# A change to a kernel

A Trainium2 kernel in raw Bass. Each change is traced through the code before it is run; then its result is given, and at the end why.

## The inputs

From the reference program:

~~~python
D_MODEL = 1024
BATCH = 1
SEQ = 512
DEPTH = 1
DEC_BATCH = 8
DEC_SEQ = 1
PAST_LEN = 4096
PAGE_SIZE = 128
HEAD_DIM = 64
NSA_HEADS = 8
NSA_KV_HEADS = 2
NSA_GROUP = NSA_HEADS // NSA_KV_HEADS
NSA_WIDTH = NSA_HEADS * HEAD_DIM
CMP_BLOCK = 32
CMP_STRIDE = 16
CMP_UNITS = CMP_BLOCK // CMP_STRIDE
SEL_BLOCK = 64
N_SELECT = 16
WINDOW = 512
DIFF_HEADS = 8
DIFF_QK_DIM = 32
DIFF_V_DIM = 2 * DIFF_QK_DIM
DIFF_WIDTH = DIFF_HEADS * DIFF_V_DIM
MIX_WIDTH = NSA_WIDTH + DIFF_WIDTH
KV_COLS = 2 * NSA_KV_HEADS * HEAD_DIM
DIFF_QK_COLS = DIFF_HEADS * 2 * DIFF_QK_DIM
PROJ_COLS = NSA_WIDTH + 3 * KV_COLS + 3 * NSA_HEADS + NSA_WIDTH + 2 * DIFF_QK_COLS + 2 * DIFF_WIDTH
ROPE_THETA = 500000.0
ROT_FRACTION = 4
Q_BLOCK = 128
NSA_Q_BLOCK = 64
NORM_EPS = 1e-6
NEG_INF = -1e30
FORCE_SCORE = 1e9
kernel_name = 'hymba_nsa_diffattn_decode_step'
~~~

The reference program's inputs, by name, type and shape:

~~~text
x_prompt: float32 [1, 512, 1024]
x_sample: float32 [8, 1, 1024]
cache_nsa_cmp_kv: float32 [1, 320, 128, 2, 2, 64]
cache_nsa_sel_kv: float32 [1, 320, 128, 2, 2, 64]
cache_diff_k: float32 [1, 320, 128, 8, 2, 32]
cache_diff_v: float32 [1, 320, 128, 8, 64]
state_nsa_win_kv: float32 [1, 8, 512, 2, 2, 64]
page_table: int32 [8, 32]
norm_w: float32 [1, 1024]
w_in: float32 [1, 1024, 3864]
nsa_q_norm: float32 [1, 64]
nsa_kc_norm: float32 [1, 64]
nsa_ks_norm: float32 [1, 64]
nsa_kw_norm: float32 [1, 64]
cmp_pos_k: float32 [1, 32, 64]
cmp_w1_k: float32 [1, 32, 64, 64]
cmp_w2_k: float32 [1, 64, 64]
cmp_pos_v: float32 [1, 32, 64]
cmp_w1_v: float32 [1, 32, 64, 64]
cmp_w2_v: float32 [1, 64, 64]
diff_q_norm: float32 [1, 32]
diff_k_norm: float32 [1, 32]
lambda_q1: float32 [1, 32]
lambda_k1: float32 [1, 32]
lambda_q2: float32 [1, 32]
lambda_k2: float32 [1, 32]
diff_out_norm: float32 [1, 64]
w_out: float32 [1, 1024, 1024]
~~~

## The kernel

This version passes the check below. Parts that the changes do not touch are left out, as marked.

~~~python
import numpy as np
import concourse.bass as bass
from concourse import mybir
from contextlib import ExitStack
F32 = mybir.dt.float32
I32 = mybir.dt.int32
ALU = mybir.AluOpType
ACT = mybir.ActivationFunctionType
AX = mybir.AxisListType
P = 128
D_MODEL, SEQ, DEC = 1024, 512, 8
PAST, PAGE, N_POOL = 4096, 128, 320
PAGES = PAST // PAGE
HD, NH, NKV, GRP = 64, 8, 2, 4
DH, DQ, DV = 8, 32, 64
KC = D_MODEL // P
TILES = SEQ // P
CHUNK, NCHUNK = 512, 8
COLS = CHUNK * NCHUNK
LP = 8
UNITS = PAST // 16
NCMP = UNITS - 1
P_UNITS = SEQ // 16
P_NCMP = P_UNITS - 1
N_CAND = 62
N_TOP = 13
SP_SLOTS = 8
# ... lines 28 to 31 left out
C_QD, C_KD, C_QN = 0, 512, 1024
C_KS, C_KW, C_VS, C_VW = 1536, 1664, 1792, 1920
# ... lines 34 to 36 left out
CONST_COLS = {}
def const_table():
# ... lines 39 to 79 left out
    add = np.where(cand < N_CAND, 2 * ((cand + 1) % 2) + (bg % 2)[:, None], 0)
# ... lines 81 to 88 left out
        CONST_COLS[name] = (at, a.shape[1])
# ... lines 90 to 92 left out
def laid_out(x):
# ... lines 94 to 107 left out
    w1 = np.stack([x["cmp_w1_k"][0], x["cmp_w1_v"][0]])
# ... lines 109 to 146 left out
def program(nc, src, dst):
    ctx = ExitStack()
    with ctx:
        def sb(name, shape, dt=F32):
# ... lines 151 to 153 left out
        consts = sb("consts", [P, src["consts"].shape[1]])
# ... lines 155 to 164 left out
        q_nsa = sb("q_nsa", [P, DEC, 64])
# ... lines 166 to 169 left out
        o_parts = sb("o_parts", [P, 3, DEC, GRP])
# ... lines 171 to 173 left out
        ones = sb("ones", [P, 1])
# ... lines 175 to 180 left out
        xn = sb("xn", [P, 4096])
        small8 = sb("small8", [P, 2048])
        banks = ctx.enter_context(nc.psum_tensor("banks", [P, 8, 512], F32))
# ... lines 184 to 189 left out
        ident = const("ident")
# ... lines 191 to 198 left out
        w1 = wide[:, 2048:4096].rearrange("p (k h l e) -> p k h l e", k=2, h=2, l=LP)
        hid = small8[:, 1024:1536].rearrange("p (k n) -> p k n", k=2)
        sig = small8[:, 1536:2048].rearrange("p (k n) -> p k n", k=2)
        cmp_pos = small8[:, 1024:1056].rearrange("p (k h l) -> p k h l", k=2, h=2)
# ... lines 203 to 205 left out
        kc_n = xn[:, 0:2048].rearrange("p (b n) -> p b n", b=DEC)
        vc_n = xn[:, 2048:4096].rearrange("p (b n) -> p b n", b=DEC)
        kc_tmp = proj[:, :, C_VD:COLS]
        scores = wide[:, 0:PAST + 1]
        def kc_t(b):
            at = C_ZD + 256 * (b % 2)
            return proj[:, b // 2, at:at + 256]
        p_cmp = xn[0:64, 0:256]
        p_cmp_t = xn[:, 256:384].rearrange("p (n m) -> p n m", n=2)
        group_p = xn[:, 384:640].rearrange("p (n g m) -> p n g m", n=2, g=8)
        group_one = xn[:, 640:672].rearrange("p (n m) -> p n m", n=2)
        imp, mine = xn[:, 672:796], xn[:, 796:804]
        rank, rank2, slot_row = xn[:, 804:812], xn[:, 812:820], xn[:, 820:836]
# ... lines 219 to 224 stand in the diff
        p_sig = spread[:, 128:192].rearrange("p (k n) -> p k n", k=2)
        p_turn = spread[0:32, 192:256].rearrange("p (u h n) -> p u h n", u=2, h=2)
        p_win = small8[0:64, 0:512]
        p_win_t = spread[:, :].rearrange("p (k m) -> p k m", k=4)
# ... lines 229 to 233 left out
        win_kt = xn[:, :].rearrange("p (b n) -> p b n", b=DEC)
        win_v = xn[:, :].rearrange("p (b k n) -> p b k n", b=DEC, k=4)
# ... lines 236 to 238 left out
        p_turned_n = xn[:, :].rearrange("p (c k n) -> p c k n", c=4, k=TILES)
# ... lines 240 to 260 left out
        S = {}
        def s(name):
            if name not in S:
                S[name] = sem(name)
            return S[name]
# ... lines 266 to 285 left out
        def turn_home(name):
            at = {"qd": C_QD, "kd": C_KD, "qn": C_QN, "kv": C_KVC, "ks": C_KS, "kw": C_KW}
# ... lines 288 to 298 left out
            return r, tp, t, kind, P * (t + 1)
        def copies_before(j, b):
# ... lines 301 to 309 stand in the diff
        def sel_step(n, name):
            return n * next(len(at) for at in STEPS.values() if name in at) + step(name)
        def page_dmas(eng, kind, cache, at, to, done):
            _, numbers = nc.values_load_multi_w_load_instructions(
                pages[0:1, bass.ds(at, 4)], engines=[kind], min_val=0, max_val=N_POOL - 1,
                skip_runtime_bounds_check_because="the DMA checks its own address")
            for g, pg in enumerate(numbers):
                rows = cache[bass.ds(pg, 1), :, :].rearrange("o p n -> (o p) n")
                eng.dma_start(to(g), rows).then_inc(done, 16)
# ... lines 319 to 325 left out
        def sel_ranked(eng, kind, q, first, last, done="sel_in"):
            _, blocks = nc.values_load_multi_w_load_instructions(
                ids[0:1, bass.ds(N_TOP * q + first - SEL_FIRST, last - first)], engines=[kind], min_val=0, max_val=N_POOL * 4 - 1,
                skip_runtime_bounds_check_because="the DMA checks its own address")
            for n, at in zip(range(first, last), blocks):
                eng.dma_start(sel_kv[64 * (n % 2):64 * (n % 2) + 64, q % 8, n // 2, :],
                              src["sel_cache"][bass.ds(at, 1), :, :].rearrange("o k n -> (o k) n")).then_inc(s(done), 16)
        def sel_fixed(eng, kind, b, done="sel_in"):
            halves = src["sel_cache"][:, :, :].rearrange("(a h g) k n -> a h k g n", h=2, g=2)
            for t in range(2):
# ... lines 336 to 338 left out
                eng.dma_start(sel_kv[64 * t:64 * t + 64, 2 * (b % 4):2 * (b % 4) + 2, 0, :],
                              halves[bass.ds(at, 1), t, :, :, :].rearrange("o k g n -> (o k) g n")).then_inc(s(done), 16)
# ... lines 341 to 344 left out
        def _(sp):
# ... lines 346 to 366 left out
            sp.dma_start(w1, src["w1"][:, :, :, :, :]).then_inc(s("w1_in"), 16)
            sp.dma_start(cmp_pos, src["cmp_pos"][:, :, :, :]).then_inc(s("w1_in"), 16)
            sp.dma_start(w2[:, :, :], src["w2"][:, :, :]).then_inc(s("w1_in"), 16)
            sp.wait_ge(s("pages_in"), 16)
            load_cmp(sp, mybir.EngineType.SP, 0)
            sp.dma_start(consts[:, :], src["consts"][:, :]).then_inc(s("consts_in"), 16)
# ... lines 373 to 448 left out
        def _(pe):
            mm, tr = nc.tensor.matmul, nc.tensor.transpose
# ... lines 451 to 469 left out
            def first_layer(b):
                if b == 1:
                    pe.wait_ge(s("cmp_in_ring"), 16 * PAGES)
                else:
                    pe.wait_ge(s("cmp_in"), 16 * PAGES * max(b, 1))
                if b > 0:
                    pe.wait_ge(s("hid_ready"), b)
                rows = cmp_home[int(b == 1)].rearrange("p t (g k h l n) -> p k h l t g n", g=8, k=2, h=2, l=LP)
                for kv in range(2):
                    for lp in range(LP):
                        for half in range(2):
                            for g in range(2):
                                to = banks[64 * g:64 * g + 64, kv, 1 - half:1 - half + UNITS].rearrange("p (t b n) -> p t b n", t=TILES, b=8)
                                last = mm(to, w1[:, kv, half, lp, :], rows[:, kv, g, lp, :, :, :], start=lp + half == 0,
                                          stop=lp == LP - 1 and half == 1, tile_position=(0, 64 * g), skip_group_check=True)
                last.then_inc(s("pre_ready"), 1)
# ... lines 486 to 494 left out
            def tile(n):
# ... lines 496 to 499 left out
                for k in range(KC):
                    last = mm(banks[:, 3 + n % 2, 0:width(c)], xt[:, k, P * t:P * t + P], w_ring[:, c % 2, k, 0:width(c)],
                              start=k == 0, stop=k == KC - 1)
                last.then_inc(s("proj_ready"), 1)
            def k_step(n):
# ... lines 505 to 510 left out
                    pe.wait_ge(s("q_placed"), 1)
                for j in range(4):
                    last = mm(banks[32 * j:32 * j + 32, 6 + i % 2, :], q_blk[:, j, b, :],
# ... lines 514 to 519 stand in the diff
                    pe.wait_ge(s("turned_kept"), n - 1)
                if name[:2] == "kc":
                    h = int(name[2:])
                    blocks = [kc_n[:, 2 * h + i // 2, P * (i % 2):P * (i % 2) + P] for i in range(4)]
                else:
                    blocks = [turn_home(name)[:, t, :] for t in range(TILES)]
                for i, of in enumerate(blocks):
                    last = tr(banks[:, n % 2, P * i:P * i + P], of, ident)
# ... lines 528 to 541 stand in the diff
            for j in range(4):
                last = tr(banks[:, 5, 8 * j:8 * j + 8], sample[:, C_QD + P * j:C_QD + P * j + P], ident[0:DEC, 0:DEC])
            last.then_inc(s("new_turned"), 1)
            tile(4)
            first_layer(1)
# ... lines 547 to 551 left out
            for b in range(2, DEC):
                at = K_TURN * (b - 2)
                first_layer(b)
# ... lines 555 to 575 left out
            for i in range(16):
# ... lines 577 to 600 left out
                    pe.wait_ge(s("kc_normed"), 1)
                    for h in range(4):
                        turn_blocks(f"kc{h}")
# ... lines 604 to 611 stand in the diff
                        for j in range(4):
                            last = mm(banks[32 * j:32 * j + 32, 5, 0:1], q_blk[:, j, b, :], k_new[:, j, b:b + 1],
                                      start=b == 0, stop=b == DEC - 1, tile_position=(0, 32 * j))
                    last.then_inc(s("own_scored"), 1)
                if i == 5:
                    pe.wait_ge(s("cmp_vector"), step("cmp_probs"))
                    for nt in range(2):
                        last = tr(banks[:, 2, 256 + 64 * nt:256 + 64 * nt + 64], p_cmp[:, P * nt:P * nt + P], ident[0:64, 0:64])
                    last.then_inc(s("cmp_tensor"), 1)
                    pe.wait_ge(s("normed"), 2)
                    turn_blocks("kd0")
                    turn_blocks("kd1")
                if i == 6:
                    pe.wait_ge(s("cmp_vector"), step("group_probs"))
# ... lines 626 to 641 stand in the diff
                if i == 8:
                    pe.wait_ge(s("turned_kept"), turn_number("kv1") + 1)
                    pe.wait_ge(s("w1_again_in"), 16)
                    pe.wait_ge(s("new_proj_used"), 7)
                    for kv in range(2):
                        for lp in range(LP):
                            for half in range(2):
                                for g in range(2):
                                    at = 256 + 64 * kv + 1 - half
                                    last = mm(banks[64 * g:64 * g + 64, 5, at:at + P_UNITS].rearrange("p (t u) -> p t u", t=TILES),
                                              w1_again[:, 2 * kv + half, HD * lp:HD * lp + HD], p_rows[:, :, :, 16 * kv + 8 * g + lp],
                                              start=lp + half == 0, stop=lp == LP - 1 and half == 1, tile_position=(0, 64 * g),
# ... lines 654 to 658 left out
                if i == 9:
                    pe.wait_ge(s("p_hid"), 1)
                    mm(banks[0:32, 5, 0:P], p_hid[:, 0, :], w2[:, 0, :], start=True, stop=True, tile_position=(0, 0))
                    for r in range(GRP):
                        last = mm(banks[32 * r:32 * r + 32, 5, P:2 * P], p_hid[:, 1, :], w2[:, 1, :], start=True, stop=True,
                                  tile_position=(0, 32 * r))
# ... lines 665 to 667 left out
                if i == 10:
                    pe.wait_ge(s("p_kc_normed"), 1)
                    tr(banks[:, 5, 448:480], p_kc, ident[0:32, 0:32]).then_inc(s("p_kc_turned"), 1)
# ... lines 671 to 678 stand in the diff
                    turn_blocks("kw")
                if i == 12:
                    pe.wait_ge(s("scores_kept"), 8)
                    for t in range(TILES):
                        for r in range(GRP):
                            for g in range(2):
                                last = mm(banks[:, 6 + g, 32 * (4 * t + r):32 * (4 * t + r) + 32],
                                          proj[64 * g:64 * g + 64, t, C_QN + P * r:C_QN + P * r + P], p_kc_t[64 * g:64 * g + 64, :],
                                          start=True, stop=True, tile_position=(64 * g, 0))
# ... lines 688 to 692 left out
                if i == 14:
                    pe.wait_ge(s("win_vector"), step("win_probs"))
                    for kt in range(4):
                        last = tr(banks[:, 2, 64 * kt:64 * kt + 64], p_win[:, P * kt:P * kt + P], ident[0:64, 0:64])
                    last.then_inc(s("win_tensor"), 1)
# ... lines 698 to 707 left out
                    for g in range(PAGES):
                        if g % 8 == 0 and g >= 16:
                            pe.wait_ge(s("probs_kept"), g // 8 - 1)
                        last = mm(banks[:, 6 + (g // 8) % 2, 64 * (g % 8):64 * (g % 8) + 64], scores[:, P * g:P * g + P], d_weights,
# ... lines 712 to 714 left out
                if i == 15:
                    pe.wait_ge(s("new_proj_used"), 8)
                    mm(banks[0:DEC, 5, 0:DH], own_rows, own_weights, start=True, stop=True).then_inc(s("own_weighted"), 1)
                    turn_blocks("z6")
                    turn_blocks("z7")
            def v_step(v):
# ... lines 721 to 724 left out
                for i in range(4):
                    last = mm(banks[32 * i:32 * i + 32, 7, :], probs_t[:, 4 * st + i, 32 * (b // 4):32 * (b // 4) + 32],
                              k_ring[:, st % 4, i, :], start=st == 0, stop=st == 7, tile_position=(0, 32 * i))
                last.then_inc(s("v_used"), 1)
            pe.wait_ge(s("probs_kept"), 4)
            for v in range(V_EARLY):
# ... lines 731 to 740 stand in the diff
                if j >= 2:
                    pe.wait_ge(s("exps"), j - 1)
# ... lines 743 to 750 stand in the diff
                    else:
                        at, q, k, rows = 64 * c, C_QN + P * r, (C_KS, C_KW)[kind - 2], 64
                    last = mm(banks[:, 2 * (j % 2) + c, 0:n].rearrange("p (k n) -> p k n", n=P), proj[at:at + rows, t, q:q + P],
                              proj[at:at + rows, 0:t + 1, k:k + P], start=True, stop=True, tile_position=(at, 0))
                last.then_inc(s("scored"), 1)
            def turn(j):
# ... lines 757 to 762 left out
                for c in range(2):
                    if kind < 2 and c == 1:
                        break
                    for k in range(t + 1):
                        last = tr(banks[:, 4 + (kind if kind < 2 else c), P * k:P * k + P], e_slot(j, c)[:, P * k:P * k + P], ident)
                last.then_inc(s("turned_p"), 1)
            def values(m):
# ... lines 770 to 775 stand in the diff
                keys = 2 * tp + 2
                for k in range(keys):
                    c0 = P if k == keys - 1 else 0
                    for h in range(2):
                        mm(banks[64 * h:64 * h + 64, 6, c0:256], proj[:, k, C_VD + P * r + 64 * h:C_VD + P * r + 64 * h + 64],
                                  p_turned_d(h)[:, k, c0:256], start=k == 0, stop=k == keys - 1, tile_position=(0, 64 * h),
                           skip_group_check=True)
                for br, at in ((0, C_VS), (1, C_VW)):
                    for k in range(keys):
                        c0 = P if k == keys - 1 else 0
                        for g in range(2):
                            mm(banks[64 * g:64 * g + 64, 6, 256 + c0:512], proj[:, k, at + 64 * g:at + 64 * g + 64],
                               p_turned_n[:, 2 * br + g, k, c0:256], start=br + k == 0, stop=False, tile_position=(0, 64 * g),
                               skip_group_check=True)
                for g in range(2):
                    last = mm(banks[64 * g:64 * g + 64, 6, 256:512].rearrange("p (t n) -> p t n", t=2), p_vc_block(r)[:, 64 * g:64 * g + 64],
                              proj[:, 2 * tp:2 * tp + 2, C_KVC + P * g:C_KVC + P * g + P], start=False, stop=True,
                              tile_position=(0, 64 * g), skip_group_check=True)
# ... lines 794 to 808 left out
            def sel_turn_max(n):
                pe.wait_ge(s("sel_vector"), sel_step(n, "sel_row_max"))
                mm(banks[64:65, 6, 0:64], small[0:64, 0:1], ident[0:64, 0:64], start=True, stop=True,
                   tile_position=(0, 64)).then_inc(s("sel_tensor"), 1)
            def sel_turn_back(n):
                pe.wait_ge(s("sel_vector"), sel_step(n, "sel_max_paired"))
                mm(banks[64:128, 6, 64:65], sel_line[0:1, 0:64], ones[0:1, 0:1], start=True, stop=True,
                   tile_position=(0, 64)).then_inc(s("sel_tensor"), 1)
            def sel_sums(n):
                pe.wait_ge(s("sel_exps"), n + 1)
                mm(banks[64:128, 6, 72:73], const("pair")[0:64, 0:64], small[0:64, 2:3], start=True, stop=True,
                   tile_position=(0, 64)).then_inc(s("sel_tensor"), 1)
# ... lines 821 to 825 left out
            def sel_values(n):
                pe.wait_ge(s("sel_vector"), sel_step(n, "sel_probs_kept"))
                pe.wait_ge(s("sel_new_in"), 64 * (n + 1))
                for qh in range(2):
                    for m in range(SP_SLOTS):
                        for i in range(4):
                            last = mm(banks[32 * i:32 * i + 32, 6, 128 + 64 * qh:192 + 64 * qh], p_sel_t[:, m, :],
                                      sel_kv[:, 4 * qh + i, m, 64:128], start=m == 0, stop=m == SP_SLOTS - 1, tile_position=(0, 32 * i))
                last.then_inc(s("sel_tensor"), 1)
            def sel_turn_out(n):
                pe.wait_ge(s("sel_vector"), sel_step(n, "sel_values_kept"))
                for qh in range(2):
                    for g in range(2):
                        own = bass.AP(tensor=consts, offset=CONST_COLS["ident"][0] + 36 * g + 16 * qh,
                                      ap=[[consts.shape[1], P], [72, 2], [1, GRP]])
                        last = mm(banks[64 * g:64 * g + 64, 6, 256 + 8 * qh:264 + 8 * qh], sel_rows[qh], own,
                                  start=True, stop=True, tile_position=(0, 64 * g))
                last.then_inc(s("sel_tensor"), 1)
            for j in range(DUOS + 4):
                for n in range(2):
                    if j == SEL_AT[n] + 5:
# ... lines 847 to 852 stand in the diff
                        pe.wait_ge(s("sel_vector"), sel_step(0 if m == SEL_AT[0] // 8 else 1, "sel_out_kept"))
                    values(m)
# ... lines 855 to 882 left out
            for r in range(GRP):
                pe.wait_ge(s("out_squared"), r + 1)
                mm(banks[:, 4 + r, :], const("blk64"), root(r), start=True, stop=True).then_inc(s("out_summed"), 1)
# ... lines 886 to 903 left out
            pe.wait_ge(s("out_roots"), GRP)
# ... lines 905 to 922 left out
        def _(act):
# ... lines 924 to 952 left out
            def keep_rows(b):
                act.wait_ge(s("rows_ready"), b + 1)
                A(kc_n[:, b, :], banks[:, 2, 0:256], ACT.Copy)
                A(vc_n[:, b, :], banks[:, 2, 256:512], ACT.Copy).then_inc(s("rows_kept"), 1)
            def keep_turn(name):
# ... lines 958 to 963 left out
                elif name[:2] == "kv":
                    act.wait_ge(s("turned"), turn_number("kv1") + 1)
                    act.wait_ge(s("p_cmp_stored"), 16)
                    kv = int(name[2:])
# ... lines 968 to 1011 left out
            for i in range(16):
# ... lines 1013 to 1028 left out
                if i == 4:
                    act.wait_ge(s("cmp_vector"), step("cmp_max"))
# ... lines 1031 to 1059 left out
                if i == 12:
                    act.wait_ge(s("win_vector"), step("win_max"))
# ... lines 1062 to 1097 left out
            def keep_b0(j):
                r, tp, t, kind, n = duo(j)
                act.wait_ge(s("turned_p"), j + 1)
                to = p_turned_d(0) if kind == 0 else p_turned_n[:, 2 * (kind - 2), :, :]
# ... lines 1102 to 1135 left out
        def _(dve):
# ... lines 1137 to 1159 left out
            def norm_heads(of, st, c, tmp, rows, table):
# ... lines 1161 to 1167 left out
                table, half = (table[:, 32:48], 4) if d == DQ else (table[:, 0:32], 8)
# ... lines 1169 to 1191 left out
            V.memset(ones[:, :], 1.0)
            V.memset(eps_col, EPS)
            V.memset(q_nsa[:, :, :], 0.0)
# ... lines 1195 to 1202 left out
            V.tensor_scalar(out_norm, out_norm, 1.0 - LAM_INIT, None, ALU.mult)
            dve.wait_ge(s("x_squared"), 1)
            V.tensor_scalar(x_rs[:, :], x_rs[:, :], 1.0 / D_MODEL, EPS, ALU.mult, ALU.add).then_inc(s("x_means"), 1)
# ... lines 1206 to 1211 stand in the diff
                L(V.tensor_scalar(to, banks[0:DEC, 5, 0:width(c)], rs, None, ALU.mult))
                for i in range(1, 4):
                    last = V.scalar_tensor_tensor(to, banks[32 * i:32 * i + DEC, 5, 0:width(c)], rs, to, ALU.mult, ALU.add)
# ... lines 1215 to 1224 left out
            V.tensor_reduce(small[:, 56:58], lam_work.rearrange("p (a d) -> p a d", a=2), AX.X, ALU.add).then_inc(s("lam_dots"), 1)
# ... lines 1226 to 1239 left out
            def a_hidden(b):
# ... lines 1241 to 1244 left out
                hidden(pre, sig[:, :, 0:NCMP], hid, NCMP).then_inc(s("hid_ready"), 1)
# ... lines 1246 to 1253 left out
            for cc in range(4):
                rows = slice(32 * cc, 32 * cc + 32)
                to = bass.AP(tensor=small8, offset=32 * cc * 2048 + cc, ap=[[2048, 32], [256, 4], [36, 8]])
# ... lines 1257 to 1291 left out
            for g in range(2):
                to = bass.AP(tensor=q_nsa, offset=64 * g * 512 + 4 * g, ap=[[512, 64], [72, 8], [1, 4]])
                V.tensor_copy(to, turned[64 * g:64 * g + 64, 0:4, :].rearrange("p r b -> p b r"))
                for par in range(2):
                    for b0 in range(2):
                        to = bass.AP(tensor=q_sel, offset=64 * par * 512 + 80 * b0 + 40 * g + 4 * par, ap=[[512, 64], [128, 4], [1, 4]])
# ... lines 1298 to 1306 left out
            V.tensor_scalar(kc_stats[:, 0:32], kc_stats[:, 0:32], 1.0 / HD, EPS, ALU.mult, ALU.add).then_inc(s("kc_means"), 1)
# ... lines 1308 to 1336 left out
            dve.wait_ge(s("cmp_tensor"), step("cmp_scored"))
            V.tensor_reduce(small[0:64, 62:63], banks[0:64, 2, 0:NCMP], AX.X, ALU.max, negate=True).then_inc(s("cmp_vector"), 1)
            dve.wait_ge(s("own_scored"), 1)
            V.tensor_copy(scores[:, PAST:PAST + 1], banks[:, 5, 0:1]).then_inc(s("own_read"), 1)
            L(V.memset(p_cmp[:, NCMP:256], 0.0))
# ... lines 1342 to 1348 left out
            L(V.scalar_tensor_tensor(block_row, block_row, 4.0, const("blockadd"), ALU.mult, ALU.add))
            dve.wait_ge(s("cmp_tensor"), step("cmp_probs_turned"))
            L(V.tensor_copy(p_cmp_t, banks[:, 2, 256:384].rearrange("p (n m) -> p n m", n=2)))
            L(V.tensor_reduce(group_one.rearrange("p n m -> p (n m)"), p_cmp_t.rearrange("p n (m r) -> p (n m) r", r=GRP),
                              AX.X, ALU.add))
            V.tensor_copy(group_p, bc(group_one, 8, 2)).then_inc(s("cmp_vector"), 1)
# ... lines 1355 to 1363 stand in the diff
            each = mine.unsqueeze(2).broadcast_to([P, 8, N_CAND])
            at = CONST_COLS["later"][0]
            later = bass.AP(tensor=consts, offset=at, ap=[[consts.shape[1], P], [1, 8], [1, N_CAND]])
            L(V.tensor_tensor(pairs, others, each, ALU.is_gt))
            L(V.tensor_reduce(rank, pairs, AX.X, ALU.add))
            L(V.tensor_tensor(pairs, others, each, ALU.is_equal))
            L(V.tensor_tensor(pairs, pairs, later, ALU.mult))
            L(V.tensor_reduce(rank2, pairs, AX.X, ALU.add))
            L(V.tensor_tensor(rank, rank, rank2, ALU.add))
            L(V.tensor_tensor(chosen, bc(rank, N_TOP, 1), const("slots").unsqueeze(2).broadcast_to([P, N_TOP, 8]), ALU.is_equal))
            L(V.tensor_tensor(chosen, chosen, bc(block_row[:, 0:8], N_TOP, 1), ALU.mult))
            V.tensor_reduce(slot_row[:, 2:15], chosen, AX.X, ALU.add)
            V.tensor_copy(slot_row[:, 0:2], block_row[:, 8:10])
            L(V.tensor_copy(slot_row[:, 15:16], block_row[:, 10:11]))
            for par in range(2):
                one = slot_row.rearrange("p (m t) -> p t m", t=2)[:, par, :]
                last = V.tensor_tensor(spread[:, P * par:P * par + P].rearrange("p (q m) -> p q m", m=SP_SLOTS),
                                       bc(one, 16, 1), const("eye16").unsqueeze(2).broadcast_to([P, 16, SP_SLOTS]), ALU.mult)
# ... lines 1382 to 1385 left out
            dve.wait_ge(s("index_spread"), 1)
            turned_ids = banks[0:1, 2, 0:2 * P].rearrange("p (t q m) -> p t q m", t=2, q=16)
# ... lines 1388 to 1393 stand in the diff
            V.memset(p_hid[:, :, P_NCMP:32], 0.0)
            for r in range(GRP):
                V.memset(p_vc_block(r), 0.0)
            dve.wait_ge(s("p_exps"), 1)
            pre = [banks[:, 5, 257 + 64 * kv:257 + 64 * kv + P_NCMP] for kv in range(2)]
            hidden(pre, p_sig[:, :, 0:P_NCMP], p_hid, P_NCMP).then_inc(s("p_hid"), 1)
            dve.wait_ge(s("win_in"), 16)
            V.tensor_copy(win_kt[:, :, 0], k_new[:, 5, :]).then_inc(s("win_vector"), 1)
# ... lines 1402 to 1404 left out
            for r in range(GRP):
                V.tensor_copy(p_vc_block(r)[32 * r:32 * r + 32, :], banks[32 * r:32 * r + 32, 5, P:2 * P])
            kc2 = p_kc.rearrange("p (h d) -> p h d", d=HD)
            L(V.tensor_tensor(p_tmp, kc2, kc2, ALU.mult))
            L(V.tensor_reduce(kc_stats[0:32, 32:34], p_tmp, AX.X, ALU.add))
            V.tensor_scalar(kc_stats[0:32, 32:34], kc_stats[0:32, 32:34], 1.0 / HD, EPS, ALU.mult, ALU.add).then_inc(s("p_kc_means"), 1)
# ... lines 1411 to 1419 left out
            dve.wait_ge(s("win_tensor"), step("win_scored"))
            V.tensor_reduce(work[0:64, 146:147], banks[0:64, 2, :], AX.X, ALU.max, negate=True).then_inc(s("win_vector"), 1)
            keep_scores(7)
            dve.wait_ge(s("scores_kept"), 8)
            V.tensor_reduce(work[:, 144:145], scores, AX.X, ALU.max, negate=True).then_inc(s("diff_max"), 1)
# ... lines 1425 to 1433 left out
            V.tensor_tensor(heads, heads, c_heads.unsqueeze(3).broadcast_to([P, 2, 16, 32]), ALU.subtract).then_inc(s("c_centred"), 1)
# ... lines 1435 to 1438 left out
            V.tensor_scalar(p_win, p_win, work[0:64, 147:148], None, ALU.mult).then_inc(s("win_vector"), 1)
# ... lines 1440 to 1462 left out
            dve.wait_ge(s("win_tensor"), step("win_probs_turned"))
            V.tensor_copy(p_win_t, banks[:, 2, 0:256].rearrange("p (k m) -> p k m", k=4)).then_inc(s("win_vector"), 1)
            dve.wait_ge(s("lam_exps"), 1)
            L(V.tensor_tensor(work[:, 158:159], small[:, 57:58], small[:, 56:57], ALU.subtract))
            L(V.tensor_scalar(work[:, 158:159], work[:, 158:159], -LAM_INIT, None, ALU.add))
            L(V.tensor_tensor(small[:, 58:59], const("e12")[:, 1:2], work[:, 158:159], ALU.mult))
            L(V.tensor_tensor(small[:, 58:59], small[:, 58:59], const("e12")[:, 0:1], ALU.add))
# ... lines 1470 to 1479 left out
            L(V.tensor_scalar(new_gates, new_gates, 1.0, None, ALU.add))
            L(V.reciprocal(new_gates, new_gates))
            L(V.tensor_scalar(new_z_exp, new_z_exp, 1.0, None, ALU.add))
# ... lines 1483 to 1493 stand in the diff
                both = banks[:, 2 * (j % 2):2 * (j % 2) + 2, :]
                diag = both[:, :, P * t:P * t + P]
                L(V.tensor_tensor(diag, diag, bc(const("causal"), 2, 1), ALU.add))
                V.tensor_reduce(row_max[:, j % 4, :], both[:, :, 0:n], AX.X, ALU.max, negate=True).then_inc(s("maxed"), 1)
            def scale(j):
# ... lines 1499 to 1503 left out
                if kind < 2:
                    V.tensor_scalar(e0, e0, sums[:, 0:1], None, ALU.mult)
                    L(V.tensor_tensor(sums[:, 1:2], sums[:, 1:2], work[:, 158:159], ALU.mult))
                    V.scalar_tensor_tensor(e0, e1, sums[:, 1:2], e0, ALU.mult, ALU.add).then_inc(s("scaled"), 1)
# ... lines 1508 to 1512 left out
            def keep_b1(j):
                r, tp, t, kind, n = duo(j)
                dve.wait_ge(s("turned_p"), j + 1)
                to = p_turned_d(1) if kind == 1 else p_turned_n[:, 2 * (kind - 2) + 1, :, :]
# ... lines 1517 to 1524 left out
            def mask_v(b):
                dve.wait_ge(s("v_used"), 8 * b + 8)
                own = const("diag").rearrange("p (b h) -> p b h", b=4)
# ... lines 1528 to 1537 left out
            def sel_place(n):
# ... lines 1539 to 1541 left out
                for g in range(2):
                    to = sel_kv[64:128, :, SP_SLOTS - 1, 0].rearrange("p (b h) -> p h b", h=2)[:, g, :]
                    last = V.tensor_copy(to, k_new[64 * g:64 * g + 64, 4, 4 * n:4 * n + 4])
                last.then_inc(s("sel_vector"), 1)
            def sel_max(n):
# ... lines 1547 to 1549 left out
                V.tensor_reduce(small[0:64, 0:1], banks[0:64, 6, :], AX.X, ALU.max).then_inc(s("sel_vector"), 1)
# ... lines 1551 to 1564 left out
            def sel_keep_probs(n):
                dve.wait_ge(s("sel_tensor"), sel_step(n, "sel_probs_turned"))
                for par in range(2):
                    of = banks[0:64, 6, :].rearrange("p (m q t r) -> p t m q r", m=SP_SLOTS, t=2, r=GRP)[:, par, :, :, :]
                    last = V.tensor_copy(p_sel_t[64 * par:64 * par + 64, :, :].rearrange("p m (q r) -> p m q r", r=GRP), of)
# ... lines 1570 to 1574 left out
            def sel_keep_out(n):
                dve.wait_ge(s("sel_tensor"), sel_step(n, "sel_out"))
                V.tensor_copy(o_parts[:, 1, 4 * n:4 * n + 4, :], banks[:, 6, 256:272].rearrange("p (b r) -> p b r", r=GRP)
# ... lines 1578 to 1581 left out
            for j in range(DUOS + 4):
                for n in range(2):
                    if j == SEL_AT[n] + 5:
                        sel_keep_values(n)
                if j < DUOS and j % 8 == V_EARLY:
# ... lines 1587 to 1592 stand in the diff
                    scale(j - 1)
                if 2 <= j < DUOS + 2 and j % 4 != 2:
                    keep_b1(j - 2)
# ... lines 1596 to 1627 left out
            V.tensor_tensor(d_new, scratch, banks[0:DEC, 3, :].rearrange("p (h d) -> p h d", d=HD), ALU.add).then_inc(s("new_out_read"), 1)
# ... lines 1629 to 1631 left out
            V.tensor_scalar(out_stats, out_stats, 1.0 / DV, EPS, ALU.mult, ALU.add).then_inc(s("new_out_means"), 1)
# ... lines 1633 to 1647 left out
            def add_x(t, turn):
                dve.wait_ge(s("y_summed"), turn)
                V.tensor_tensor(proj[:, t, 1024:2048].rearrange("p (c n) -> p c n", c=2), banks[:, 2 * t:2 * t + 2, :],
                                x_again[:, t, :].rearrange("p (c n) -> p c n", c=2), ALU.add).then_inc(s("y_ready"), 1)
# ... lines 1652 to 1664 left out
        def _(pool):
# ... lines 1666 to 1675 left out
            pool.dma_start(w1_again, src["w1"][:, :, :, :, :].rearrange("p k h l e -> p (k h) (l e)")).then_inc(s("w1_again_in"), 16)
# ... lines 1677 to 1679 left out
                    pool.dma_start(dst[name][:, c:c + P].rearrange("(t p) n -> p t n", p=P), proj[:, :, at:at + P]).then_inc(s("p_ks_stored"), 16)
            pool.wait_ge(s("proj_kept"), 20)
            pool.dma_start(dst["p_cmp"][:, :].rearrange("(t p) n -> p t n", p=P), proj[:, :, C_KVC:C_KVC + 256]).then_inc(s("p_cmp_stored"), 16)
# ... lines 1683 to 1688 stand in the diff
            pool.wait_ge(s("win_in"), 32)
            for b in range(DEC):
                pool.dma_start(win_v[0:1, b, 0, :], sample[b:b + 1, C_VW:C_VW + P]).then_inc(s("win_new_in"), 16)
# ... lines 1692 to 1717 left out
def build(nc, arrays):
    src = {k: nc.dram_tensor(f"in_{k}", a.shape, mybir.dt.from_np(a.dtype), kind="ExternalInput").ap() for k, a in arrays.items()}
# ... lines 1720 to 1735 left out
~~~

## The check

Each version is built for the chip and then run in the instruction-level simulator with its race detector on. The run must end, and the outputs must be finite and agree with the reference within bounds. A version can fail by a data race, a semaphore race, a deadlock, NaN or inf, wrong values, a read of memory that it has not written, or a refusal by the build. The simulator fills memory that was never written with NaN and refuses most reads of bytes that still belong to an earlier tile.

## Change 1, to the kernel above

~~~diff
--- before.py
+++ after.py
@@ -219,6 +219,9 @@
         own = xn[:, 1024:1088].rearrange("p (j g) -> p j g", g=8)
         pairs = xn[:, 1088:1088 + 8 * N_CAND].rearrange("p (j i) -> p j i", i=N_CAND)
         chosen = xn[:, 1600:1600 + 8 * N_TOP].rearrange("p (s j) -> p s j", j=8)
+        cmp_rows, win_rows = xn[:, 1720:1976], xn[:, 0:256]
+        pos_w1 = xn[:, 0:2048].rearrange("p (k h l e) -> p k h l e", k=2, h=2, l=LP)
+        pos_sum = xn[:, 2048:2176].rearrange("p (k e) -> p k e", k=2)
         p_kc_t, block_row = picked[:, 0:32], small[:, 4:15]
         p_hid = picked[:, 32:96].rearrange("p (k n) -> p k n", k=2)
         p_kc, p_tmp = spread[0:32, 0:128], spread[0:32, 128:256].rearrange("p (h d) -> p h d", d=HD)
@@ -301,9 +304,9 @@
             return 3 * (j // 4) + ((0, 1, 1, 2), (0, 0, 1, 2))[b][j % 4]
         STEPS = {"sel_tensor": ("sel_scored", "sel_max_turned", "sel_max_back", "sel_summed", "sel_probs_turned", "sel_valued", "sel_out"),
                  "sel_vector": ("sel_placed", "sel_row_max", "sel_max_paired", "sel_max_neg", "sel_probs", "sel_probs_kept", "sel_values_kept", "sel_out_kept"),
-                 "win_tensor": ("win_scored", "win_probs_turned", "win_out"),
-                 "win_vector": ("win_key_placed", "win_max", "win_probs", "win_probs_kept", "win_read"),
-                 "cmp_tensor": ("cmp_scored", "cmp_probs_turned", "importance"),
+                 "win_tensor": ("win_scored", "win_probs_turned", "win_valued", "win_out"),
+                 "win_vector": ("win_key_placed", "win_max", "win_probs", "win_probs_kept", "win_rows_kept", "win_read"),
+                 "cmp_tensor": ("cmp_scored", "cmp_probs_turned", "importance", "cmp_out"),
                  "cmp_vector": ("cmp_max", "cmp_probs", "group_probs")}
         def step(name):
             return next(at.index(name) + 1 for at in STEPS.values() if name in at)
@@ -514,6 +517,13 @@
                               k_ring[:, n % 4, :, P * j:P * j + P], start=b == 0, stop=b == DEC - 1,
                               tile_position=(0, 32 * j))
                 last.then_inc(s("k_used"), 1)
+            def turn_own(rows, to, half):
+                for g in range(2):
+                    own = bass.AP(tensor=consts, offset=CONST_COLS["ident"][0] + 4 * g,
+                                  ap=[[consts.shape[1], P], [40, 4], [1, GRP]])
+                    last = mm(to[64 * g:64 * g + 64, 16 * half:16 * half + 16], rows[:, P * half + 64 * g:P * half + 64 * g + 64], own,
+                              start=True, stop=True, tile_position=(0, 64 * g))
+                return last
             def turn_blocks(name):
                 n = turn_number(name)
                 if n >= 2:
@@ -528,14 +538,13 @@
                 last.then_inc(s("turned"), 1)
             new_projection(0)
             pe.wait_ge(s("w1_in"), 48)
+            first_layer(0)
+            pe.wait_ge(s("pos_summed"), 1)
             for kv in range(2):
-                for lh in range(2 * LP):
-                    for g in range(2):
-                        last = mm(banks[64 * g:64 * g + 64, 2, kv:kv + 1], w1[:, kv, lh // LP, lh % LP, :],
-                                  cmp_pos[:, kv, lh // LP, lh % LP:lh % LP + 1],
-                                  start=lh == 0, stop=lh == 2 * LP - 1, tile_position=(0, 64 * g))
+                for g in range(2):
+                    last = mm(banks[64 * g:64 * g + 64, 2, kv:kv + 1], pos_sum[:, kv, :], ones[:, 0:1],
+                              start=True, stop=True, tile_position=(0, 64 * g))
             last.then_inc(s("bias_ready"), 1)
-            first_layer(0)
             pe.wait_ge(s("new_normed"), 1)
             pe.wait_ge(s("consts_in"), 32)
             pe.wait_ge(s("new_proj_used"), 1)
@@ -604,8 +613,11 @@
                 if i == 4:
                     pe.wait_ge(s("turned_kept"), turn_number("kc3") + 1)
                     pe.wait_ge(s("rows_kept"), DEC)
-                    for b in range(DEC):
-                        last = mm(banks[0:64, 2, 0:NCMP], q_nsa[:, b, :], kc_t(b)[:, 0:NCMP], start=b == 0, stop=b == DEC - 1)
+                    for m in range(4):
+                        for half in range(2):
+                            b = 4 * half + m
+                            last = mm(banks[32 * half:32 * half + 32, 2, 0:NCMP], q_nsa[:, b, 32 * half:32 * half + 32],
+                                      kc_t(b)[:, 0:NCMP], start=m == 0, stop=m == 3, tile_position=(0, 32 * half))
                     last.then_inc(s("cmp_tensor"), 1)
                     pe.wait_ge(s("new_proj_used"), 6)
                     for b in range(DEC):
@@ -626,16 +638,20 @@
                     for nt in range(2):
                         mm(banks[:, 2, 0:2 * N_CAND], group_p[:, nt, :, :].rearrange("p g m -> p (g m)"),
                            const("overlap")[:, 124 * nt:124 * nt + 124], start=nt == 0, stop=nt == 1)
-                    for b in range(DEC):
+                    for half in range(2):
                         for nt in range(2):
-                            last = mm(banks[:, 2, 128 + 8 * b:136 + 8 * b], vc_n[:, b, P * nt:P * nt + P], p_cmp_t[:, nt, 8 * b:8 * b + 8],
-                                      start=nt == 0, stop=nt == 1)
+                            for m in range(4):
+                                last = mm(banks[32 * m:32 * m + 32, 2, P + P * half:2 * P + P * half], p_cmp_t[:, nt, 32 * half:32 * half + 32],
+                                          vc_n[:, 4 * half + m, P * nt:P * nt + P], start=nt == 0, stop=nt == 1, tile_position=(0, 32 * m))
                     last.then_inc(s("cmp_tensor"), 1)
                     pe.wait_ge(s("proj_kept"), 20)
                     turn_blocks("kv0")
                     turn_blocks("kv1")
                 if i == 7:
                     pe.wait_ge(s("rows_spread"), 1)
+                    for half in range(2):
+                        last = turn_own(cmp_rows, banks[:, 2, 384:416], half)
+                    last.then_inc(s("cmp_tensor"), 1)
                     mm(banks[0:1, 2, 0:2 * P], ones[:, 0:1], spread[:, :], start=True, stop=True).then_inc(s("index_spread"), 1)
                     turn_blocks("kd2")
                     turn_blocks("kd3")
@@ -671,8 +687,11 @@
                 if i == 11:
                     pe.wait_ge(s("win_vector"), step("win_key_placed"))
                     pe.wait_ge(s("index_ready"), 1)
-                    for b in range(DEC):
-                        last = mm(banks[0:64, 2, :], q_nsa[:, b, :], win_kt[:, b, :], start=b == 0, stop=b == DEC - 1)
+                    for m in range(4):
+                        for half in range(2):
+                            b = 4 * half + m
+                            last = mm(banks[32 * half:32 * half + 32, 2, :], q_nsa[:, b, 32 * half:32 * half + 32], win_kt[:, b, :],
+                                      start=m == 0, stop=m == 3, tile_position=(0, 32 * half))
                     last.then_inc(s("win_tensor"), 1)
                     pe.wait_ge(s("normed"), 4)
                     turn_blocks("ks")
@@ -731,10 +750,11 @@
                 v_step(v)
             pe.wait_ge(s("win_vector"), step("win_probs_kept"))
             pe.wait_ge(s("win_new_in"), 16 * DEC)
-            for b in range(DEC):
+            for half in range(2):
                 for kt in range(4):
-                    last = mm(banks[:, 2, 256 + 8 * b:264 + 8 * b], win_v[:, b, kt, :], p_win_t[:, kt, 8 * b:8 * b + 8],
-                              start=kt == 0, stop=kt == 3)
+                    for m in range(4):
+                        last = mm(banks[32 * m:32 * m + 32, 6, P * half:P * half + P], p_win_t[:, kt, 32 * half:32 * half + 32],
+                                  win_v[:, 4 * half + m, kt, :], start=kt == 0, stop=kt == 3, tile_position=(0, 32 * m))
             last.then_inc(s("win_tensor"), 1)
             def scores_of(j):
                 r, tp, t, kind, n = duo(j)
@@ -743,8 +763,6 @@
                 else:
                     pe.wait_ge(s("proj_kept"), 32)
                     pe.wait_ge(s("turned_kept"), N_TURNS)
-                    if j == 1:
-                        pe.wait_ge(s("win_vector"), step("win_read"))
                 for c in range(2):
                     if kind < 2:
                         at, q, k, rows = 64 * kind + 32 * c, C_QD + P * r, C_KD + P * r, 32
@@ -770,6 +788,8 @@
                 r, tp = m // 2, m % 2
                 pe.wait_ge(s("b0_kept"), 6 * m + 6)
                 pe.wait_ge(s("b1_kept"), 6 * m + 6)
+                if m == 0:
+                    pe.wait_ge(s("win_vector"), step("win_read"))
                 if m > 0:
                     pe.wait_ge(s("pv_d_kept"), m)
                     pe.wait_ge(s("pv_n_kept"), m)
@@ -847,6 +867,11 @@
                         sel_values(n)
                 if j < DUOS:
                     scores_of(j)
+                if j == 1:
+                    pe.wait_ge(s("win_vector"), step("win_rows_kept"))
+                    for half in range(2):
+                        last = turn_own(win_rows, banks[:, 6, 256:288], half)
+                    last.then_inc(s("win_tensor"), 1)
                 if j >= 10 and j % 8 == 2:
                     m = j // 8 - 1
                     if m in (SEL_AT[0] // 8, SEL_AT[1] // 8):
@@ -1206,6 +1231,10 @@
             dve.wait_ge(s("x_roots"), 1)
             L(V.reciprocal(x_rs[:, :], x_rs[:, :]))
             V.tensor_scalar(neg_rs, x_rs[:, 0:TILES], -1.0, None, ALU.mult).then_inc(s("x_rs_ready"), 1)
+            dve.wait_ge(s("w1_in"), 48)
+            L(V.tensor_tensor(pos_w1.rearrange("p k h l e -> p (k h l) e"), w1.rearrange("p k h l e -> p (k h l) e"),
+                              cmp_pos.rearrange("p k h l -> p (k h l)").unsqueeze(2).broadcast_to([P, 4 * LP, HD]), ALU.mult))
+            V.tensor_reduce(pos_sum, pos_w1.rearrange("p k h l e -> p k e (h l)"), AX.X, ALU.add).then_inc(s("pos_summed"), 1)
             def sum_new(c):
                 to, rs = sample[:, c * CHUNK:c * CHUNK + width(c)], x_rs[0:DEC, TILES:TILES + 1]
                 dve.wait_ge(s("new_proj_ready"), c + 1)
@@ -1355,9 +1384,7 @@
             silu_z(21)
             dve.wait_ge(s("cmp_tensor"), step("importance"))
             L(V.tensor_copy(imp, banks[:, 2, 0:2 * N_CAND]))
-            for g in range(2):
-                rows = slice(64 * g, 64 * g + 64)
-                V.tensor_copy(o_parts[rows, 0, :, :], banks[rows, 2, 128:192].rearrange("p (b h r) -> p b h r", h=2, r=GRP)[:, :, g, :])
+            V.tensor_copy(cmp_rows, banks[:, 2, 128:384])
             L(V.tensor_tensor(own, imp[:, 0:64].rearrange("p (g j) -> p j g", g=8), bc(const("mine"), 8, 1), ALU.mult))
             L(V.tensor_reduce(mine, own, AX.X, ALU.add))
             others = bc(imp[:, N_CAND:2 * N_CAND], 8, 1)
@@ -1388,6 +1415,8 @@
             to = ids[:, :].rearrange("p (q n) -> p q n", q=16)
             V.tensor_copy(to[:, :, 0:N_TOP:2], turned_ids[:, 0, :, 1:SP_SLOTS])
             V.tensor_copy(to[:, :, 1:N_TOP:2], turned_ids[:, 1, :, 1:SP_SLOTS - 1]).then_inc(s("index_ready"), 1)
+            dve.wait_ge(s("cmp_tensor"), step("cmp_out"))
+            V.tensor_copy(o_parts[:, 0, :, :], banks[:, 2, 384:416].rearrange("p (b r) -> p b r", r=GRP))
             sum_new(6)
             silu_z(23)
             keep_scores(6)
@@ -1483,11 +1512,8 @@
             L(V.reciprocal(new_z_exp, new_z_exp))
             L(V.tensor_tensor(new_z, new_z, new_z_exp, ALU.mult))
             dve.sem_inc(s("new_z_gated"), 1)
-            dve.wait_ge(s("win_tensor"), step("win_out"))
-            for g in range(2):
-                rows = slice(64 * g, 64 * g + 64)
-                last = V.tensor_copy(o_parts[rows, 2, :, :], banks[rows, 2, 256:320].rearrange("p (b h r) -> p b h r", h=2, r=GRP)[:, :, g, :])
-            last.then_inc(s("win_vector"), 1)
+            dve.wait_ge(s("win_tensor"), step("win_valued"))
+            V.tensor_copy(win_rows, banks[:, 6, 0:256]).then_inc(s("win_vector"), 1)
             def mask_max(j):
                 r, tp, t, kind, n = duo(j)
                 dve.wait_ge(s("scored"), j + 1)
@@ -1587,6 +1613,9 @@
                     mask_v(j // 8)
                 if j < DUOS:
                     mask_max(j)
+                if j == 1:
+                    dve.wait_ge(s("win_tensor"), step("win_out"))
+                    V.tensor_copy(o_parts[:, 2, :, :], banks[:, 6, 256:288].rearrange("p (b r) -> p b r", r=GRP)).then_inc(s("win_vector"), 1)
                 if j < DUOS and j % 8 == V_EARLY:
                     keep_v(j // 8)
                 if 1 <= j < DUOS + 1:
@@ -1683,6 +1712,7 @@
             pool.wait_ge(s("new_proj_used"), 5)
             pool.dma_start(dst["s_cmp"][:, :], sample[:, C_KVC:C_KVC + 256]).then_inc(s("s_stored"), 16)
             pool.wait_ge(s("ranked"), 1)
+            pool.wait_ge(s("cmp_tensor"), step("cmp_out"))
             pool.dma_start(win_kt, src["win_kt"][:, :, :]).then_inc(s("win_in"), 16)
             pool.wait_ge(s("win_tensor"), step("win_scored"))
             pool.dma_start(win_v, src["win_v"][:, :, :, :]).then_inc(s("win_in"), 16)
~~~

### Trace

1. Hunks in order.
 - Views: `cmp_rows` = xn[1720:1976], `win_rows` = xn[0:256], `pos_w1` = xn[0:2048], `pos_sum` = xn[2048:2176].
 - STEPS: `win_valued`, `win_rows_kept` and `cmp_out` added.
 - `turn_own`: fp32 matmul against strided identity columns.
 - Bias: `pos_w1`/`pos_sum` on the vector engine, then four matmuls into bank 2 columns 0 and 1; `first_layer(0)` moves ahead.
 - i==4 and i==11: scores split into two column tiles of 32 rows.
 - i==6: values into bank 2 columns 128:384, four column tiles.
 - i==7: `turn_own` into bank 2 columns 384:416.
 - Window values: bank 6 columns 0:256, then `turn_own` into 256:288 at j==1.
 - The `win_read` wait moves from `scores_of(1)` to `values(0)`.
 - Vector: copies to `cmp_rows`, `o_parts[:,0]`, `win_rows`, `o_parts[:,2]`.
 - Pool: a `cmp_out` wait before the `win_kt` load.

2. Step counts. `cmp_tensor`: i==4 gives 1, i==5 gives 2, i==6 gives 3, i==7 gives 4; `cmp_out` is index 4. `win_tensor`: i==11, i==14, the window values, j==1 give 1 to 4; `win_out` is 4. `win_vector`: key placed 1, max 2, probs 3, probs kept 4, `win_rows` copy 5, `o_parts` copy 6; `win_read` is 6. The names agree with the increments. `step` takes the first tuple holding the name, and no name is repeated across tuples.

3. Bias arithmetic. `cmp_pos` is [P, k, h, l], `w1` is [P, k, h, l, e]. The old bias was sum over p and lh of w1·pos, for each e and kv. The new one multiplies elementwise (32 rows of 64), reduces over (h l), then contracts p with `ones`. The output is [64,1] per g. Same value. `(k h l)` merges evenly strided dims: strides 1024, 512, 64 in `w1` and 16, 8, 1 in `cmp_pos`. `4 * LP` = 32 equals 2·2·8. In the reduce, (h l) merges to 16 with stride 64, so the pattern is p, k, e, (hl): four dims, as in other instructions of the kernel. The result `pos_sum` is [P,2,64], matching.

4. Does anything else occupy xn at the bias stage? `kc_n` (xn 0:2048) and `vc_n` are first written by `keep_rows(0)`, after `rows_ready`; those rows need `hid`, which needs `pre_ready` and the bias. `keep_rows(0)` writes 0:2048 and 2048:4096. `pos_sum` is read by the tensor engine before `bias_ready`, and the row matmuls of b=0 are later on the same engine, completing in order. `pos_w1` reads finish before `pos_summed`. That orders the overwrite through `pos_summed` → PE → `rows_ready`. What precedes? xn by its name may hold x for the normalisation; any earlier accesses would lie in left-out lines, such as 346 to 366 and 924 to 952. On the vector engine the block sits after `x_roots`, which follows `x_squared`, so squaring is over. Whether another engine still reads or fills xn then is in left-out lines.

5. `cmp_pos` shares small8 1024:1056 with `hid`. Formerly the PE read of `cmp_pos` preceded `bias_ready`. Now the vector engine reads it before `pos_summed`, and `hidden` on the same vector engine writes `hid` far later, after waiting on PE work. `sig` lies at 1536 and is separate. `wide` is also read by `first_layer`, and `w1` is complete at 48. Closed.

6. Deadlock at startup: PE runs `new_projection(0)`, `first_layer(0)`, then waits `pos_summed`. `first_layer(0)` waits `cmp_in` 16·PAGES, loaded by SP after `pages_in`. The vector block waits `x_roots` and `w1_in` before `sum_new`; SP issues the `w1` DMAs before `load_cmp`. None of those waits is on PE. `first_layer(0)` uses banks 0 and 1; the bias uses bank 2. `ones` is set by an early memset on the vector engine, which precedes `pos_summed`. Closed.

7. Bias groups: for each g, kv=0 then kv=1, each `start=True` and complete in one matmul. The second `start` clears bits but leaves the data of column 0, as the Trainium skill's PSUM page states. Closed.

8. Scores at i==4. `q_nsa` is [P, DEC, 64] with `at = 64*g*512 + 4*g`, steps [72, 8]: b lands at 64b + 8b + 4g, so within b's block the nonzero columns are 8b+4g..+3. For b=4·half+m, 8b = 32·half+8m, inside 32·half..+32. Other b's of the other half contribute zero to those rows. Output rows 32·half..+32, tile (0, 32·half). The two groups use different quadrants, so their `start` flags are independent. Columns 0:255 and 0:512 fit one bank. Closed for i==4 and i==11.

9. Values at i==6. `p_cmp_t[:, nt, 32*half:+32]` is [128, 32] stationary; `vc_n[:, 4*half+m, 128nt:+128]` is moving, [128,128]. The output is rows 32m, columns 128+128·half: 32 rows by 128. Are the operands oriented correctly? The old form had `vc_n` as lhsT giving features by heads; the new one gives heads by features from the same contraction. Within quadrant m, half 0 runs nt=0, 1, then half 1 runs nt=0, 1: the loop is half, nt, m, so each quadrant's group closes before the next `start`. Bank 2 columns 0:124 hold the finished importance data, which is kept. Closed.
 Columns 128:384 overlap the `p_cmp_t` source at 256:384. The vector engine copied that before `group_probs`, which i==6 awaits. Closed.

10. `turn_own(cmp_rows, ..., half)`: lhsT = rows[:, 128·half+64g : +64], contraction over 128 rows; `own` picks identity columns 4g + 40m + r. Quadrant m row for b=4half+m is local index 8m+4g+r, so the partition is 32m+8m+4g+r = 40m+4g+r. Correct. Output columns 16·half + 4m + r = 4b + r, matching `"p (b r)"`. Output rows 64g: feature e of head group g. Correct.

11. Is `cmp_rows` free? It spans 1720:1976. `chosen` is 1600:1704, `pairs` 1088:1584, so there is no overlap with those. Its bytes were `kc_n` b=6..7; the last readers of `kc_n` are `kc` turns, before i==4. The other views in xn above 1704 are not among the printed ones before `win_kt`. The vector copy is not wrapped in `L`, but the next vector ops use `imp`. PE waits on `rows_spread`, whose increment follows the `spread` writes several vector instructions later, in lines 1382 to 1385. Does that cover the copy? Many `L` waits on later vector instructions lie between, and ScalarE/VectorE queues are strict FIFO; the copy at 1376 (`slot_row[:, 0:2]`) has the same unwrapped form. Closed.

12. Bank 2 at i==7: `turn_own` writes columns 384:416, then the index matmul writes row 0, columns 0:256 with `start=True`. Only bits clear; data of 384:416 stays. The `cmp_rows` copy read bank 2 before `rows_spread`. Vector reads `turned_ids` after `index_spread`, with `cmp_out` completing earlier on PE. The `o_parts` copy then comes after `index_ready`: at i==11 PE writes bank 2 columns 0:512 after waiting `index_ready` and `win_key_placed`.

13. Does that wait cover the new `o_parts[:, 0]` read? `index_ready` does not, because it precedes the copy. `win_key_placed` is incremented by `V.tensor_copy(win_kt[:, :, 0], ...)` later on the same vector queue, after `hidden` and others, with intervening `L` waits and the wait on `p_exps`. In-order vector completion therefore orders the read before i==11. Closed.

14. Pool: `win_kt` overwrites all of xn, including `cmp_rows`. It now waits `cmp_out`, the last PE read of `cmp_rows`. `ranked` covers the rest as before. PE reaches i==7 without needing `win_in`. Closed.

15. Window values: bank 6 columns 0:256. Earlier users of bank 6 include `k_step`, which alternates 6 and 7, and the probability turns at i==14, which use 6 and 7.
 `pe.wait_ge(s("probs_kept"), 4)` precedes the `v_step` loop, covering the last group. `v_step` writes bank 7. So bank 6 is free. The i==12 scores in bank 6 come before those turns. Each quadrant again finishes half 0 before half 1.

16. `win_rows` = xn[0:256] overlaps `win_v` b=0 and `p_turned_n`. The vector engine waits `win_valued` (3), incremented on the last PE matmul, so all `win_v` reads are done before the copy. Who overwrites `win_rows`? `keep_b0`/`keep_b1` write `p_turned_n` for kinds 2 and 3 only. `p_turned_n` c=0, g=0 (xn 0:1024) is first written by ACT `keep_b0` for kind 2.

17. Is that ordered after `turn_own(win_rows)` on PE at j==1? `duo(j)` is in left-out lines, but any `keep_b0(j)` waits `turned_p` j+1. `turn(j)` is issued on PE no earlier than the trip that follows its scores, `scale` and exps. By the vector loop `scale(j-1)` runs at trip j and `keep_b1(j-2)` at trip j, so turn(0) happens around PE trip 2. A kind-2 duo is at least the third or later, and its turn follows PE j==1. In-order PE completion closes it.

18. Deadlock at j==1: PE waits `win_rows_kept` (5), which vector posts before its loop, after `win_valued`. PE issues scores(0), scores(1), then `turn_own`. Vector trip 1 does `mask_max(1)`, then waits `win_out` (4), then copies. Nothing in the vector trip 0 needs PE beyond scored 1. No cycle. If `duo` turns happened on PE at j==1 before this block, they would need `scaled` 1, posted by vector trip 1 after its `win_out` wait. The diff context shows `scores_of(j)` directly before the new block and only `sel_` calls above it, so no turn precedes it. Closed.

19. Removing `scores_of(1)`'s `win_read` wait: it guarded bank 2 (2·(1%2)+0 = 2) against the old `o_parts` read. The window outputs now sit in bank 6, so bank 2's last reader is `p_win_t`'s copy, before `win_probs_kept`, which PE awaits. Closed. Bank 6's next writer is `values(0)` at j==10 or a `sel_` routine; `values(0)` waits `win_read` 6. A `sel_` routine starting before j==10 would depend on SEL_AT, left out; its vector waits come after trip 1 in any case.

20. `o_parts` coverage: branches 0 and 2 are now written for all 128 partitions, `[P, 8, 4]` from 32 columns, matching. GpSimd touches no PSUM.

21. Remaining exposure: step 4's xn content at the time of `pos_w1`. The riskiest new access is that write, against x loads or squares in left-out lines. `dve.wait_ge(s("x_roots"), 1)` closes squaring by its dependence on the sums. The second is ACT's `p_turned_n` write against `win_rows`, closed by `turned_p`. No printed line yields a fault, so the forecast is a pass.

Verdict before the run: it passes the check (chance of passing: 77 in 100).

### Result

The version passed the check. It also gave the right result on a Trainium2 chip.

## Why change 1 passed

A near version failed with a data race:

~~~text
PsumBankConflict: PSUM bank conflict (core 0): DVE READ(banks) and the earlier PE WRITE(banks) both use PSUM bank 2, partitions 0-31, and nothing orders them: the earlier instruction is PE instruction #1134 and engine DVE is only synchronized with PE instructions through #1131.
Prior Instruction I-6949 :  PE Matmult out=[dt.float32@banks_set+1424:[[4096, 64], [1, 16]]] in=[dt.float32@consts_set:[[1616, 128], [40, 4], [1, 4]], dt.float32@xn_set+1848:[[4096, 128], [1, 64]]] start_tensor_calc=True stop_tensor_calc=True tile_size=(128, 64) tile_position=(0, 0) 
[cut]
~~~

From that version to this one:

~~~diff
--- before.py
+++ after.py
@@ -650,8 +650,8 @@
                 if i == 7:
                     pe.wait_ge(s("rows_spread"), 1)
-                    mm(banks[0:1, 2, 0:2 * P], ones[:, 0:1], spread[:, :], start=True, stop=True).then_inc(s("index_spread"), 1)
                     for half in range(2):
                         last = turn_own(cmp_rows, banks[:, 2, 384:416], half)
                     last.then_inc(s("cmp_tensor"), 1)
+                    mm(banks[0:1, 2, 0:2 * P], ones[:, 0:1], spread[:, :], start=True, stop=True).then_inc(s("index_spread"), 1)
                     turn_blocks("kd2")
                     turn_blocks("kd3")
~~~

The tightest place is the shared use of PSUM bank 2 at `i == 7`. Two PE pieces write it: `turn_own` into columns 384:416 and the index matmul into row 0, columns 0:256. The vector engine then reads `turned_ids` from that bank after `dve.wait_ge(s("index_spread"), 1)`.

Here the index matmul is issued last, so its `index_spread` increment comes after the four `turn_own` matmuls. The Trainium skill's TensorE page states that matmuls start and complete in program order, so that one wait covers every PE write to the bank. The columns are disjoint, but the PSUM page's rule is by bank and quadrant, not by address.

The near version issued the index matmul first. The message says DVE was synchronized with PE only through #1131, while #1134 still wrote bank 2. That write prints `[1, 16]` columns at offset 1424, which is bank 2 column 400, from xn at 1848: the `half = 1`, `g = 0` matmul of `turn_own`. #1131 is likely the index matmul, and the DVE read likely one of the `turned_ids` copies, whose instruction is cut from the message. The `cmp_out` wait comes only after those copies.

The trace in hindsight. The forecast was right. Step 12 decided it: "with `cmp_out` completing earlier on PE" is the order the near version lacked, though the step did not name the bank conflict as the risk.

Step 4 is false in "`keep_rows(0)` writes 0:2048 and 2048:4096": it writes `kc_n[:, 0, :]` and `vc_n[:, 0, :]`, which are xn 0:256 and 2048:2304; the ordering it argues does not depend on this. Step 16 is right that c=0 of `p_turned_n` is xn 0:1024 and is written by `keep_b0` for kind 2. In step 17 the order of kinds in `duo` is left out, so "third or later" is a guess.

Step 11's claim about `kc_n` is right: b=6 and 7 are 1536:2048. Its sentence that the other views above 1704 are not among the printed ones is false: `vc_n` and `pos_sum` are printed but start at 2048, clear of `cmp_rows`, and `pos_w1` covers those bytes but is used up before `pos_summed`.

Steps 4, 11, 17 and 19 rested on left-out lines; the pass settles their doubts for the simulator's checks.

To carry over. When PE work is added to a PSUM bank that another engine reads, check that the reader has waited, directly or through another engine's wait, for an increment by the last PE write to that bank and quadrant before the read, by a later matmul or by a later drain of PE, even where the columns are disjoint.
